# A change to a kernel

A Trainium2 kernel in Tile. Each change is traced through the code before it is run; then its result is given, and at the end why.

## The inputs

From the reference program:

~~~python
D_MODEL = 1024
BATCH = 1
SEQ = 512
DEPTH = 1
DEC_BATCH = 1
DEC_SEQ = 256
PAST_LEN = 128
N_HEADS = 8
QK_NOPE = 64
QK_ROPE = 32
V_HEAD = 64
Q_LORA = 384
KV_LORA = 256
ATTN_WIDTH = N_HEADS * V_HEAD
ROPE_THETA = 10000.0
Q_BLOCK = 128
ATTN_SCALE = (QK_NOPE + QK_ROPE) ** -0.5
CONV_CH = D_MODEL - ATTN_WIDTH
CONV_K = 31
CONV_PAD = (CONV_K - 1) // 2
IN_WIDTH = Q_LORA + KV_LORA + QK_ROPE + 2 * CONV_CH
MIX_WIDTH = ATTN_WIDTH + CONV_CH
D_FF = -(-8 * D_MODEL // (3 * 256)) * 256
EPS = 1e-6
kernel_name = "hymba_mla_conformer_encoder"
_first_inputs = setup_inputs
_narrow_inputs = setup_inputs
~~~

The reference program's inputs, by name, type and shape:

~~~text
x_prompt: float32 [1, 512, 1024]
x_sample: float32 [1, 256, 1024]
norm1_g: float32 [1, 1024]
w_in: float32 [1, 1024, 1696]
q_norm_g: float32 [1, 384]
w_uq: float32 [1, 384, 768]
kv_norm_g: float32 [1, 256]
w_ukv: float32 [1, 256, 1024]
dw_w: float32 [1, 31, 512]
dw_b: float32 [1, 512]
conv_ln_g: float32 [1, 512]
conv_ln_b: float32 [1, 512]
attn_out_g: float32 [1, 512]
conv_out_g: float32 [1, 512]
w_out: float32 [1, 1024, 1024]
norm2_g: float32 [1, 1024]
w_gate: float32 [1, 1024, 2816]
w_up: float32 [1, 1024, 2816]
w_down: float32 [1, 2816, 1024]
final_g: float32 [1024]
~~~

## The kernel

This version passes the check below. Parts that the changes do not touch are left out, as marked.

~~~python
import math
from contextlib import ExitStack
import numpy as np
import concourse.bass as bass
import concourse.tile as tile
from concourse import mybir
from concourse.masks import make_identity
from concourse._compat import with_exitstack
F32 = mybir.dt.float32
F32R = mybir.dt.float32r
BF16 = mybir.dt.bfloat16
AF = mybir.ActivationFunctionType
ALU = mybir.AluOpType
AX = mybir.AxisListType
PSUM = bass.MemoryType.PSUM
D = 1024
S0, S1 = 512, 256
T = S0 + S1
NB = T // 128
H, DN, DR, DV = 8, 64, 32, 64
DQ = DN + DR
QL, KL = 384, 256
CC = 512
KW = 31
PAD = 15
FF = 2816
NF = FF // 128
EPS = 1e-6
SCALE = DQ ** -0.5
C_G1, C_QG, C_KG, C_DW, C_DB, C_LG, C_LB, C_OG, C_COS, C_SIN = 0, 8, 11, 13, 137, 141, 145, 149, 157, 253
C_N = 349
RATE = {"A": 0.6, "B": 1.4, "C": 0.5, "D": 1.0, "S": 1.0, "F": 1.2}
SAMPLE_RATE = 0.2
TAPW = 4
# ... lines 35 to 51 left out
):
    nc = tc.nc
    ACT, DVE, POOL, PE = nc.scalar, nc.vector, nc.gpsimd, nc.tensor
    def pool(name, bufs=1, side="left", space=None, reuse="pool"):
        if space is None:
            cm = tc.tile_pool(name=name, bufs=bufs, side=side, reuse_waits=reuse)
        else:
            cm = tc.tile_pool(name=name, bufs=bufs, space=space, side=side, reuse_waits=reuse)
        es = ExitStack()
        p = es.enter_context(cm)
        return p, es.close
    cpool = ctx.enter_context(tc.tile_pool(name="cpool", bufs=1))
    small = ctx.enter_context(tc.tile_pool(name="small", bufs=4))
    stg = ctx.enter_context(tc.tile_pool(name="stg", bufs=4))
    arena = ctx.enter_context(tc.tile_pool(name="arena", bufs=1))
    dram = ctx.enter_context(tc.tile_pool(name="dram", bufs=1, space=bass.MemoryType.DRAM))
    NSA = 4608
    uid = [0]
    def nm(s):
        uid[0] += 1
        return f"{s}_{uid[0]}"
    def region(tag, cols, dtype):
        return arena.tile([128, cols], dtype, tag=tag, name=nm(tag))
    ra_ = region("ra", 12288, F32R)
    sas = [region(f"sa{i}", NSA, F32R) for i in range(2)]
    def load(src, cols):
        t = stg.tile([128, 1024], F32, tag="st", name=nm("st"))
        nc.sync.dma_start(t[:, :cols], src)
        return t
    last_act = [None]
    def split(dst_hi, dst_lo, src, scale=None):
        if scale is None:
            last_act[0] = ACT.copy(dst_hi, src)
            DVE.tensor_sub(dst_lo, src, dst_hi.bitcast(F32))
        else:
            ACT.activation(dst_hi, src, AF.Copy, scale=scale)
            DVE.scalar_tensor_tensor(dst_lo, src, scale, dst_hi.bitcast(F32), ALU.mult, ALU.subtract)
    def wsplit(wp, src, cols, scales=None):
        t = load(src, cols)
        hi, lo = wp(cols), wp(cols)
        if scales is None:
            split(hi, lo, t[:, :cols])
        else:
            n = cols // len(scales)
            for i, sc in enumerate(scales):
                sl = slice(i * n, (i + 1) * n)
                split(hi[:, sl], lo[:, sl], t[:, sl], sc)
        return hi, lo
    ident = cpool.tile([128, 128], F32, name="ident")
    make_identity(nc, ident)
    ones = cpool.tile([128, 128], F32, name="ones")
    DVE.memset(ones, 1.0)
    mhalf = cpool.tile([128, 8], F32, name="mhalf")
    DVE.memset(mhalf, -0.5)
    g1 = cpool.tile([128, 8], F32, name="g1")
    nc.scalar.dma_start(g1, cst[:, C_G1 : C_G1 + 8])
    c = cpool.tile([128, C_N], F32, name="c")
    r1 = cpool.tile([128, NB], F32, name="r1")
    r1sq = cpool.tile([128, NB], F32, name="r1sq")
    rsum = cpool.tile([128, NB, H], F32, name="rsum")
    asum = cpool.tile([128, NB, H], F32, name="asum")
    ngmx = cpool.tile([128, NB, H], F32, name="ngmx")
    fq = cpool.tile([128, NB], F32, name="fq")
    fms = cpool.tile([128, 2 * NB], F32, name="fms")
    def rpow(ms, scale, n, tag):
        v = small.tile([128, n], F32, tag=tag + "v", name=nm("v"))
        POOL.tensor_scalar(v, ms, scale, EPS, ALU.mult, ALU.add)
        r = small.tile([128, n], F32, tag=tag + "r", name=nm("r"))
        POOL.tensor_tensor(r, v, mhalf[:, :n], op=ALU.pow)
        return r
    SEQ = ((0, S0), (S0, S1))
    SB = ((0, 4), (4, 2))
    def rtiles(parts=128):
        at = {(0, 0): 0, (0, 1): 4096, (1, 0): 8192, (1, 1): 10240}
        return [
            [
                ra_[:parts, at[s, w] : at[s, w] + 8 * SEQ[s][1]].rearrange("p (k n) -> p k n", k=8)
                for w in range(2)
            ]
            for s in range(2)
        ]
    def sa(off, cols):
        i = off // NSA
        return sas[i][:, off - i * NSA : off - i * NSA + cols]
# ... lines 136 to 140 left out
    def wab(cols=1024):
        i = wturn[0] % 12
        wturn[0] += 1
        if i < 8:
            return sa(i // 4 * NSA + i % 4 * 1024, cols)
        return wab2.tile([128, cols], F32R, tag="w", name=nm("w"))
# ... lines 147 to 149 left out
    acc = [[accp.tile([128, n], F32, tag=f"acc{s}{i}", name=f"acc{s}{i}") for i in range(4)] for s, (_, n) in enumerate(SEQ)]
    u = [
        [up.tile([128, n + 2 * PAD], F32, tag=f"u{s}", name=f"u{s}{i}", bufs=4) for i in range(4)]
# ... lines 153 to 159 left out
    def conv_chunk(i, j):
        return wsplit(wab, wconv[i, j], 1024)
    ss = small.tile([128, NB], F32, tag="ss", name="ss")
    xr = [xrp.tile([128, D], F32, tag="xr", name=nm("xr"), bufs=2) for _ in range(NB)]
# ... lines 164 to 166 left out
    slab = [
        [acc[s][k // 2] if k % 2 else u[s][k // 2][:, PAD : PAD + n] for s, (_, n) in enumerate(SEQ)]
        for k in range(8)
    ]
    t0 = stg.tile([128, 1024], F32, tag="st", name=nm("st"))
    for k in range(8):
# ... lines 173 to 177 left out
        for s, (o, n) in enumerate(SEQ):
            (nc.scalar if k == 0 else nc.sync).dma_start(slab[k][s], xT[:, k, o : o + n])
        if k == 5:
            nc.sync.dma_start(c, cst)
# ... lines 182 to 191 left out
    rb = ta.tile([128, T], F32, name="rb")
    def build_rb():
        v1 = small.tile([128, NB], F32, tag="v1", name="v1")
        DVE.tensor_scalar(v1, ss, 1.0, EPS, ALU.mult, ALU.add)
        POOL.tensor_tensor(r1, v1, mhalf[:, :NB], op=ALU.pow)
        DVE.tensor_mul(r1sq, r1, r1)
        pr = [psA.tile([128, 512], F32, tag="p", name=nm("prb")) for _ in range(2)]
        for b in range(NB):
            dg = ta.tile([128, 128], F32, tag="dg", name=nm("dg"), bufs=3)
            DVE.tensor_scalar_mul(dg, ident, r1[:, b : b + 1])
            PE.matmul(pr[b // 4][:, (b % 4) * 128 : (b % 4 + 1) * 128], ones, dg, start=True, stop=True)
        for s, (o, n) in enumerate(SEQ):
            ACT.activation(rb[:, o : o + n], pr[s][:, :n], AF.Copy, scale=0.5)
    def conv_taps(i, s):
        w = lambda j: c[:, C_DW + i * KW + j : C_DW + i * KW + j + 1]
        n = SEQ[s][1]
        a, us = acc[s][i], u[s][i]
        ACT.activation(a, us[:, :n], AF.Identity, bias=c[:, C_DB + i : C_DB + i + 1], scale=w(0))
        for j in range(1, KW):
            yield n / 512, lambda j=j: DVE.scalar_tensor_tensor(a, us[:, j : j + n], w(j), a, ALU.mult, ALU.add)
    taps = [[], []]
    def next_tap(s):
        while taps[s]:
            g = taps[s].pop(0)
            nxt = next(g, None)
            if nxt is not None:
                taps[s].insert(min(TAPW - 1, len(taps[s])), g)
                return nxt
        return None
    pace = {"rate": 0.0, "due": 0.0, "s": SAMPLE_RATE}
    def tap_some(t):
        pace["due"] += t * (pace["rate"] if taps[0] else pace["rate"] * pace["s"])
        while pace["due"] > 0:
            nxt = next_tap(0) or next_tap(1)
            if nxt is None:
                pace["due"] = 0.0
                return
            cost, issue = nxt
            pace["due"] -= cost
            issue()
    def tap_all(s):
        while True:
            nxt = next_tap(s)
            if nxt is None:
                return
            nxt[1]()
    def pinned(ins):
        if pin[0]:
            tc.keep_in_program_order(ins)
    pin = [False]
    def mm(out, lhsT, rhs, start, stop):
        pinned(PE.matmul(out, lhsT, rhs, start=start, stop=stop))
        n = rhs.shape[-1]
        tap_some(n / 2400 * (4 if rhs.dtype == F32 else 1))
    pcs = {}
    pace["rate"] = RATE["A"]
    def glu(i):
        for s, (o, n) in enumerate(SEQ):
            t1 = ta.tile([128, 512], F32, tag="t1", name=nm("t1"), bufs=2)
            t2 = ta.tile([128, 512], F32, tag="t2", name=nm("t2"), bufs=2)
            DVE.tensor_mul(t1[:, :n], pcs[i][1][s], rb[:, o : o + n])
            ACT.activation(t1[:, :n], t1[:, :n], AF.Tanh)
            DVE.tensor_mul(t2[:, :n], pcs[i][0][s], rb[:, o : o + n])
            DVE.scalar_tensor_tensor(
                u[s][i][:, PAD : PAD + n], t1[:, :n], 1.0, t2[:, :n], ALU.add, ALU.mult
            )
            taps[s].append(conv_taps(i, s))
    WTN = [960] * 4 + [768] * 2
    wt_ch = []
    def wt_load():
        j = len(wt_ch)
        wt_ch.append(wsplit(wab, wtm[:, j * 960 : j * 960 + WTN[j]], WTN[j]))
    for i in range(4):
        pp = [psA.tile([128, 512], F32, tag="p", name=nm("pc")) for _ in range(3)]
        ps = [[pp[0], pp[2][:, :256]], [pp[1], pp[2][:, 256:]]]
        for k in range(8):
            hi, lo = wc[i, k // 4]
            if i == 1 and k == 6:
                build_rb()
                glu(0)
            if 0 < i < 3 and k % 4 == 3:
                wc[i + 1, k // 4] = conv_chunk(i + 1, k // 4)
            if i == 3 and k in (1, 3, 5, 6, 7):
                wt_load()
            if i > 1 and k == 1:
                glu(i - 1)
            for ag in range(2):
                o = (k % 4) * 256 + ag * 128
                for wt, w in ((hi, 0), (hi, 1), (lo, 0)):
                    for s in range(2):
                        mm(
                            ps[ag][s], wt[:, o : o + 128], hT[s][w][:, k, :],
                            start=(k == 0 and wt is hi and w == 0 and (s == 0 or ag == 0)),
                            stop=(k == 7 and wt is lo and (s == 0 or ag == 1)),
                        )
        pcs[i] = ps
# ... lines 288 to 291 left out
    def ring(p):
        return lambda cols: p.tile([128, cols], F32R, tag="w", name=nm("w"))
# ... lines 294 to 296 left out
    def wkv_load():
        kk = len(wkv)
        wkv.append(wsplit(ring(wkvp), wukv[:, kk, :], 1024, [c[:, C_KG + kk : C_KG + kk + 1]]))
    cq = [[cTp.tile([128, 3, n], F32R, name=f"cq{s}{w}") for w in range(2)] for s, (_, n) in enumerate(SEQ)]
    ck = [[cTp.tile([128, 2, n], F32R, name=f"ck{s}{w}") for w in range(2)] for s, (_, n) in enumerate(SEQ)]
    krope = cTp.tile([128, NB, DQ], F32, name="krope")
    POOL.memset(krope[:, :, :DN], 0.0)
    def rope(dst, src, b, n, tp):
        cs = c[:, None, C_COS + b * 16 : C_COS + (b + 1) * 16].to_broadcast([128, 2 * n, 16])
        sn = c[:, None, C_SIN + b * 16 : C_SIN + (b + 1) * 16].to_broadcast([128, 2 * n, 16])
        if tp is None:
            t_ = stg.tile([128, 1024], F32, tag="st", name=nm("st"))
# ... lines 309 to 312 left out
        else:
            tcs = tp.tile([128, n, 2, 16], F32, tag=f"rc{n}", name=nm("rc"), bufs=2)
            tsn = tp.tile([128, n, 2, 16], F32, tag=f"rs{n}", name=nm("rs"), bufs=2)
# ... lines 316 to 324 left out
    def loc(b):
        s = b // 4
        return s, slice((b % 4) * 128, (b % 4 + 1) * 128)
    def tm_mm(b, hook=None):
        pq = psA.tile([128, 512], F32, tag="p", name=nm("pq"))
        pt = psA.tile([128, 512], F32, tag="p", name=nm("pt"))
        s, bs = loc(b)
        for k in range(8):
            if k == 1 and hook:
                hook()
            jq, oq = cqw[k]
            jt, ot = tlw[k]
            for x, w in ((0, 0), (0, 1), (1, 0)):
                st, sp = (k == 0 and x == 0 and w == 0), (k == 7 and x == 1)
                ht = hT[s][x][:, k, bs]
                mm(pq[:, :QL], ht, wt_ch[jq][w][:, oq : oq + QL], start=st, stop=sp)
                mm(pt[:, :288], ht, wt_ch[jt][w][:, ot : ot + 288], start=st, stop=sp)
        ms = small.tile([128, 2], F32, tag="ms", name=nm("ms"))
        scr = tb_.tile([128, QL], BF16, tag="scr", name=nm("scr"), bufs=1)
        zq = tb_.tile([128, QL], F32, tag="zq", name=nm("zq"), bufs=2)
        zk = tb_.tile([128, KL], F32, tag="zk", name=nm("zk"), bufs=2)
        kr = tb_.tile([128, DR], F32, tag="kr", name=nm("kr"), bufs=2)
# ... lines 347 to 351 left out
        fk = small.tile([128, 1], F32, tag="fk", name=nm("fk"))
# ... lines 353 to 357 left out
    def tm_tr(b):
        zq, zk = zs.pop(b)
        s, bs = loc(b)
        p1 = psA.tile([128, 512], F32, tag="p", name=nm("ptq"))
        p2 = psA.tile([128, 512], F32, tag="p", name=nm("ptk"))
        for k in range(2):
            PE.transpose(p2[:, k * 128 : (k + 1) * 128], zk[:, k * 128 : (k + 1) * 128], ident)
        for k in range(3):
            PE.transpose(p1[:, k * 128 : (k + 1) * 128], zq[:, k * 128 : (k + 1) * 128], ident)
        split(ck[s][0][:, :, bs], ck[s][1][:, :, bs], p2[:, :256].rearrange("p (k n) -> p k n", k=2))
        split(cq[s][0][:, :, bs], cq[s][1][:, :, bs], p1[:, :384].rearrange("p (k n) -> p k n", k=3))
    for b in range(NB):
        tm_mm(b, (lambda: glu(3)) if b == 0 else None)
        if b == 0:
            ta_close()
# ... lines 373 to 379 left out
    def kr_up(s):
        b0, nb = SB[s]
        n = SEQ[s][1]
        pk = psA.tile([128, 512], F32, tag="p", name=nm("pkr"))
        for b in range(nb):
            PE.transpose(pk[:DQ, b * 128 : (b + 1) * 128], krope[:, b0 + b, :], ident)
        kh, kl = kT[s][0][DN:DQ], kT[s][1][DN:DQ]
        ACT.copy(kh[:, 0, :], pk[DN:DQ, :n])
        DVE.tensor_sub(kl[:, 0, :], pk[DN:DQ, :n], kh[:, 0, :].bitcast(F32))
    def kr_copy(s, h):
        if h < H:
            for t in kT[s]:
                ACT.copy(t[DN:DQ, h, :], t[DN:DQ, 0, :].bitcast(F32))
    def q_up(b):
        s, bs = loc(b)
        pp = [psA.tile([128, 512], F32, tag="p", name=nm("pqu")) for _ in range(2)]
        for kk in range(3):
            for x, w in ((0, 0), (0, 1), (1, 0)):
                for n in range(2):
                    mm(
                        pp[n][:, :384], cq[s][x][:, kk, bs], wq[kk][w][:, n * 384 : (n + 1) * 384],
                        start=(kk == 0 and x == 0 and w == 0), stop=(kk == 2 and x == 1),
                    )
        for n in range(2):
            ACT.activation(qt[b][:, n * 384 : (n + 1) * 384], pp[n][:, :384], AF.Copy, scale=fq[:, b : b + 1])
        if b >= 4:
            q_rope(b)
    def q_rope(b):
        qr = qt[b].rearrange("p (h d) -> p h d", h=H)[:, :, DN:]
        rope(qr, qr, b, H, None)
    def v_up(b):
        s, bs = loc(b)
        pv = psA.tile([128, 512], F32, tag="p", name=nm("pv"))
        for kk in range(2):
            for x, w in ((0, 0), (0, 1), (1, 0)):
                mm(
                    pv, ck[s][x][:, kk, bs], wkv[kk][w][:, 512:1024],
                    start=(kk == 0 and x == 0 and w == 0), stop=(kk == 1 and x == 1),
                )
        ACT.copy(vt[b], pv)
    def k_up(p, s):
        n = SEQ[s][1]
        pp = psA.tile([128, 512], F32, tag="p", name=nm("pku"))
        for kk in range(2):
            for w, x in ((0, 0), (0, 1), (1, 0)):
                mm(
                    pp[:, :n], wkv[kk][w][:, p * 128 : (p + 1) * 128], ck[s][x][:, kk, :],
                    start=(kk == 0 and w == 0 and x == 0), stop=(kk == 1 and w == 1),
                )
        hd = [(kT[s][0][:DN, 2 * p + j, :], kT[s][1][:DN, 2 * p + j, :], pp[j * DN : (j + 1) * DN, :n]) for j in range(2)]
        for hi, lo, src in hd:
            ACT.copy(hi, src)
        for hi, lo, src in hd:
            DVE.tensor_sub(lo, src, hi.bitcast(F32))
    for p in range(4):
        k_up(p, 0)
    wab_close()
    vp, v_close = pool("vp", side="right")
    qturn = [0]
    def wqt(cols):
        qturn[0] += 1
        return sa(4608 + (qturn[0] - 1) * 768, cols)
    vt = [vp.tile([128, H * DV], F32, tag=f"v{b}", name=f"vt{b}") for b in range(NB)]
    sas[0] = region("sa0", NSA, F32)
    qt = [sa(b * 768, 768) for b in range(NB)]
    wq = [wsplit(wqt, wuq[:, kk, :], 768, [c[:, C_QG + kk : C_QG + kk + 1]]) for kk in range(3)]
    for b in range(4):
        v_up(b)
        if b == 1:
            tm_tr(NB - 1)
    kr_up(0)
    q_up(0)
    for p in range(4):
        k_up(p, 1)
    kr_up(1)
    for b in (4, 5):
        v_up(b)
    for j, b in enumerate((4, 5, 1, 2, 3)):
        q_up(b)
        for h in (2 * j + 1, 2 * j + 2):
            kr_copy(1, h)
    wkvp_close()
    tb_close()
    cT_close()
    psA_close()
    pace["rate"] = RATE["D"]
    atp, at_close = pool("atp", reuse="tile")
    tmp, tmp_close = pool("tmp", reuse="tile")
    dp, dp_close = pool("dp", reuse="tile")
    xp, xp_close = pool("xp", side="right")
    psD, psD_close = pool("psD", space=PSUM, reuse="tile")
    psX, psX_close = pool("psX", space=PSUM, side="right", reuse="tile")
    TAGS = {
        "s": [(psD, "s", 1), (psX, "sx", 2), (psX, "sx", 2)],
        "t": [(psD, "t", 1), (psX, "tx", 1)],
        "o": [(psD, "o", 1)],
        "l": [(psD, "l", 1), (psX, "lx", 1)],
    }
    turn = {"s": 0, "t": 0, "o": 0, "l": 0}
    def pst(kind, name):
        ch = TAGS[kind]
        p, tag, bufs = ch[turn[kind] % len(ch)]
        turn[kind] += 1
        return p.tile([128, 512], F32, tag=tag, name=nm(name), bufs=bufs)
    attnT = [atp.tile([128, 4, n], F32, name=f"attnT{s}") for s, (_, n) in enumerate(SEQ)]
    rc = cpool.tile([128, NB], F32, name="rc")
    ra = cpool.tile([128, NB], F32, name="ra")
    def acc_cols(s, i, b=None):
        return acc[s][i] if b is None else acc[s][i][:, b * 128 : (b + 1) * 128]
    cz = {}
    def conv_ln(b):
        s = b // 4
        pt = pst("l", "pcl")
        for i in range(4):
            pinned(PE.transpose(pt[:, i * 128 : (i + 1) * 128], acc_cols(s, i, b % 4), ident))
        bst = small.tile([128, 6], F32, tag="bst", name=nm("bst"))
        mv = small.tile([128, 2], F32, tag="mv", name=nm("mv"))
        DVE.bn_stats(bst, pt)
        DVE.bn_aggr(mv, bst)
        rs = rpow(mv[:, 1:2], 1.0, 1, "ln")
        nmr = small.tile([128, 1], F32, tag="nmr", name=nm("nmr"))
        POOL.tensor_scalar(nmr, mv[:, 0:1], rs, -1.0, ALU.mult, ALU.mult)
        z = up.tile([128, CC], F32, tag="u0", name=nm("z"), bufs=4)
        ACT.activation(z, pt, AF.Identity, bias=nmr, scale=rs)
        cz[b] = z
    prcs = {}
    def conv_act1(s, i):
        b0, nb = SB[s]
        n = SEQ[s][1]
        pt = pst("l", "pca")
        for b in range(nb):
            pinned(PE.transpose(pt[:, b * 128 : (b + 1) * 128], cz[b0 + b][:, i * 128 : (i + 1) * 128], ident))
        if s == 0:
            yt = tmp.tile([128, 512], F32, tag="th", name=nm("yt"), bufs=3)
            th = tmp.tile([128, 512], F32, tag="th", name=nm("th"), bufs=3)
        else:
            h = slice(i % 2 * 256, i % 2 * 256 + 256)
            if i == 0:
                prcs["y"] = tmp.tile([128, 512], F32, tag="th", name=nm("yt"), bufs=3)
            if i % 2 == 0:
                prcs["h"] = tmp.tile([128, 512], F32, tag="th", name=nm("th"), bufs=3)
            yt, th = prcs["y"][:, h], prcs["h"][:, h]
        g, bb = c[:, C_LG + i : C_LG + i + 1], c[:, C_LB + i : C_LB + i + 1]
        ACT.activation(yt[:, :n], pt[:, :n], AF.Identity, bias=bb, scale=g)
        ACT.activation(th[:, :n], yt[:, :n], AF.Tanh, scale=0.5)
        d = acc_cols(s, i)
        DVE.scalar_tensor_tensor(d, th[:, :n], 1.0, yt[:, :n], ALU.add, ALU.mult)
        ACT.activation(th[:, :n], d, AF.Square, scale=0.5 * CC ** -0.5)
        prcs[s, i] = th
    def conv_act2(s, i):
        b0, nb = SB[s]
        if i == 0:
            prcs[s] = pst("o", "prc")
        pr, th = prcs[s], prcs.pop((s, i))
        for b in range(nb):
            mm(
                pr[:, 2 * b : 2 * b + 2], th[:, b * 128 : (b + 1) * 128], ones[:, :2],
                start=(i == 0 and b == 0), stop=(i == 3 and b == nb - 1),
            )
        if i < 3:
            return
        v = small.tile([128, 4], F32, tag="rcv", name=nm("rcv"))
        DVE.tensor_scalar(
            v[:, :nb], pr[:, : 2 * nb].rearrange("p (b two) -> p b two", two=2)[:, :, 0],
            1.0, EPS, ALU.mult, ALU.add,
        )
        bs = slice(b0, b0 + nb)
        POOL.tensor_tensor(rc[:, bs], v[:, :nb], mhalf[:, :nb], op=ALU.pow)
        POOL.tensor_scalar(rc[:, bs], rc[:, bs], 0.5, None, ALU.mult)
    zat = {}
    def attn_norm(b):
        attn_norm1(b)
        attn_norm2(b)
    def attn_norm1(b):
        s, bs = loc(b)
        pt = pst("l", "pan")
        for i in range(4):
            pinned(PE.transpose(pt[:, i * 128 : (i + 1) * 128], attnT[s][:, i, bs], ident))
        zat[b] = z = up.tile([128, CC], F32, tag="u0", name=nm("z"), bufs=4)
        DVE.tensor_mul(
            z.rearrange("p (h d) -> p h d", h=H),
            pt.rearrange("p (h d) -> p h d", h=H),
            rsum[:, b, :].unsqueeze(2).to_broadcast([128, H, DV]),
        )
    def attn_norm2(b):
        s, bs = loc(b)
        z = zat.pop(b)
        p2 = pst("l", "pcb")
        for i in range(4):
            pinned(PE.transpose(p2[:, i * 128 : (i + 1) * 128], z[:, i * 128 : (i + 1) * 128], ident))
        split(mT[s][0][:, :4, bs], mT[s][1][:, :4, bs], p2.rearrange("p (k n) -> p k n", k=4))
        ms = small.tile([128, 1], F32, tag="cms", name=nm("cms"))
        th = tmp.tile([128, CC], F32, tag="th", name=nm("th"), bufs=3)
        ACT.activation(th, z, AF.Square, scale=CC ** -0.5, accum_out=ms)
        v = small.tile([128, 1], F32, tag="crv", name=nm("v"))
        POOL.tensor_scalar(v, ms, 1.0, EPS, ALU.mult, ALU.add)
        POOL.tensor_tensor(ra[:, b : b + 1], v, mhalf[:, :1], op=ALU.pow)
    sas[1] = region("sa1", NSA, F32)
    PT_ = [sa(NSA + i * 512, 512) for i in (8,)]
    PT_ += [dp.tile([128, 512], F32, tag=f"PT{i}", name=f"PT{i}") for i in range(7)]
    ptile = [0]
    def pt_tile():
        ptile[0] += 1
        return PT_[(ptile[0] - 1) % 8]
    units = [(1, (2 * p, 2 * p + 1)) for p in range(H // 2)] + [(0, (h,)) for h in range(H)]
    qTs, Ps, PTs = {}, {}, {}
    pturn = [0]
    def st_q(un):
        s, hs = units[un]
        b0, nb = SB[s]
        pt = pst("t", "ptq")
        for j, h in enumerate(hs):
            for b in range(nb):
                o = (j * nb + b) * 128
                PE.transpose(pt[:DQ, o : o + 128], qt[b0 + b][:, h * DQ : (h + 1) * DQ], ident)
        qh = dp.tile([DQ, 512], F32R, tag="qh", name=nm("qh"), bufs=2)
        ql = dp.tile([DQ, 512], F32R, tag="ql", name=nm("ql"), bufs=2)
        split(qh, ql, pt[:DQ, :])
        qTs[un] = qh, ql
    def st_s(un):
        s, hs = units[un]
        b0, nb = SB[s]
        n = SEQ[s][1]
        m = len(hs)
        qh, ql = qTs.pop(un)
        Ps[un] = []
        for b in range(nb):
            ps = pst("s", "pss")
            P = sa(NSA + (pturn[0] % 8) * 512, 512)
            pturn[0] += 1
            for j, h in enumerate(hs):
                q_ = slice((j * nb + b) * 128, (j * nb + b + 1) * 128)
                js = slice(j * n, (j + 1) * n)
                kh, kl = kT[s][0][:, h, :], kT[s][1][:, h, :]
                mm(ps[:, js], qh[:, q_], kh, start=True, stop=False)
                mm(ps[:, js], qh[:, q_], kl, start=False, stop=False)
                mm(ps[:, js], ql[:, q_], kh, start=False, stop=True)
            mx = ngmx[:, b0 + b, hs[0] : hs[0] + m]
            DVE.tensor_reduce(mx, ps.rearrange("p (j n) -> p j n", j=m), AX.X, ALU.max, negate=True)
            for j, h in enumerate(hs):
                js = slice(j * n, (j + 1) * n)
                ACT.activation(
                    P[:, js], ps[:, js], AF.Exp,
                    bias=ngmx[:, b0 + b, h : h + 1], accum_out=asum[:, b0 + b, h : h + 1],
                )
            Ps[un].append(P)
    def st_t(un):
        s, hs = units[un]
        nb = SB[s][1]
        n = SEQ[s][1]
        P = Ps.pop(un)
        PTs[un] = []
        for kt in range(nb):
            pt = pst("t", "ptp")
            for j in range(len(hs)):
                for b in range(nb):
                    o = (j * nb + b) * 128
                    PE.transpose(pt[:, o : o + 128], P[b][:, j * n + kt * 128 : j * n + (kt + 1) * 128], ident)
            PT = pt_tile()
            ACT.copy(PT, pt)
            PTs[un].append(PT)
    def st_v(un):
        s, hs = units[un]
        b0, nb = SB[s]
        n = SEQ[s][1]
        p = hs[-1] // 2
        po = pst("o", "po")
        for kt in range(nb):
            for j in range(2):
                h = 2 * p + j
                PT = PTs[un - 1 + j][kt] if s == 0 else PTs[un][kt][:, j * n : (j + 1) * n]
                mm(
                    po[j * DV : (j + 1) * DV, :n], vt[b0 + kt][:, h * DV : (h + 1) * DV], PT,
                    start=(kt == 0), stop=(kt == nb - 1),
                )
        ACT.copy(attnT[s][:, p, :], po[:, :n])
    def unit_step(i):
        if i < 4:
            kr_copy(0, 2 * i + 1)
            kr_copy(0, 2 * i + 2)
        if i + 1 < len(units):
            st_q(i + 1)
        if i < len(units):
            st_s(i)
        if i >= 1:
            st_t(i - 1)
            s, hs = units[i - 1]
            if hs[-1] % 2 == 1:
                st_v(i - 1)
            if hs[-1] == H - 1:
                bs = slice(SB[s][0], SB[s][0] + SB[s][1])
                DVE.reciprocal(rsum[:, bs, :], asum[:, bs, :])
    x1 = {}
    xall = xp.tile([128, NB * D], F32, name="xall")
    def load_x(b):
        x1[b] = xall[:, b * D : (b + 1) * D]
        nc.sync.dma_start(x1[b], xtok[b * 128 : (b + 1) * 128, :])
    def mtiles(off):
        return [
            [
                ra_[:, off[s] + w * 4 * n : off[s] + (w + 1) * 4 * n].rearrange("p (k n) -> p k n", k=4)
                for w in range(2)
            ]
            for s, (_, n) in enumerate(SEQ)
        ]
    mT = mtiles((0, 4096))
    cvT = mtiles((8192, 6144))
    def conv_split(s):
        for k in range(4):
            split(cvT[s][0][:, k, :], cvT[s][1][:, k, :], acc[s][k])
    def og(k):
        return c[:, C_OG + k : C_OG + k + 1]
    def conv_w(o):
        sas[o] = region(f"sa{o}", NSA, F32R)
        at = iter([o * 4608 + i * 1024 for i in range(4)])
        return [wsplit(lambda cols: sa(next(at), cols), wout[o, kp], 1024, [og(2 * kp), og(2 * kp + 1)]) for kp in (2, 3)]
    def out_mm(p, b, t, w):
        s, bs = loc(b)
        for k in range(4):
            wk = w(k)
            for x, y_ in ((0, 0), (0, 1), (1, 0)):
                mm(p, t[s][x][:, k, bs], wk[y_], start=(k == 0 and x == 0 and y_ == 0), stop=(k == 3 and x == 1))
    def out_add(p, b, o, f):
        xs = x1[b][:, o * 512 : (o + 1) * 512]
        DVE.scalar_tensor_tensor(xs, p, f[:, b : b + 1], xs, ALU.mult, ALU.add)
    def out_conv(b, o, wc_, p):
        def w(k):
            return [t[:, (k % 2) * 512 : (k % 2 + 1) * 512] for t in wc_[k // 2]]
        out_mm(p, b, cvT, w)
        out_add(p, b, o, rc)
    def oc(b, o):
        out_conv(b, o, wc1 if o else wc0, pst("s", "pe"))
    st_q(0)
    for i in range(len(units) + 1):
        unit_step(i)
        if i < 3:
            pin[0] = True
            for b in (2 * i, 2 * i + 1) if i < 2 else ():
                q_rope(b)
            pin[0] = False
        if i == LN0:
            tap_all(0)
            pace["s"] = 1.0
            pin[0] = True
            conv_ln(0)
            conv_ln(1)
            pin[0] = False
        elif i == LN0 + 1:
            conv_ln(2)
            conv_ln(3)
        elif i == LN0 + 2:
            for k in range(4):
                conv_act1(0, k)
                conv_act2(0, k)
            for b in range(NB):
                load_x(b)
        elif i == LN0 + 4:
            attn_norm(4)
            attn_norm(5)
            conv_split(0)
        elif i == LN0 + 7:
            wc0 = conv_w(0)
    oc(0, 0)
    oc(1, 0)
    wc1 = conv_w(1)
    pin[0] = True
    TAGS["l"] += TAGS["t"]
    TAGS["s"].append(TAGS["o"][0])
    attn_norm1(0)
    attn_norm1(1)
    oc(2, 0)
    attn_norm2(0)
    attn_norm2(1)
    attn_norm1(2)
    attn_norm1(3)
    oc(3, 0)
    attn_norm2(2)
    attn_norm2(3)
    TAGS["s"].pop()
    oc(0, 1)
    tap_all(1)
    oc(1, 1)
    conv_ln(4)
    conv_ln(5)
    oc(2, 1)
    for k in range(4):
        conv_act1(1, k)
    oc(3, 1)
    for k in range(4):
        conv_act2(1, k)
    conv_split(1)
    psX_close()
    psD_close()
    ps8, ps8_close = pool("ps8", space=PSUM, reuse="tile")
    def in_turn(tiles):
        at = [0]
        def take(*_):
            at[0] += 1
            return tiles[(at[0] - 1) % len(tiles)]
        return take
    bank = in_turn([ps8.tile([128, 512], F32, tag=f"g{i}", name=f"bank{i}") for i in range(8)])
    for b in (4, 5):
        out_conv(b, 0, wc0, bank("pe"))
        out_conv(b, 1, wc1, bank("pe"))
    dp_close()
    tmp_close()
    at_close()
    u_close()
    acc_close()
    rawp, raw_close = pool("rawp", reuse="tile")
    wp2, wp2_close = pool("wp2", side="right", reuse="tile")
    et, et_close = pool("et", side="right", reuse="tile")
    g2 = et.tile([128, D], F32, tag="g2", name="g2")
    nc.sync.dma_start(g2, rows[0:1, :].to_broadcast([128, D]))
    HT = 384
    def blk(t, i):
        return t[:, i * 1536 : (i + 1) * 1536].rearrange("p (k n) -> p k n", k=4)
    wxp, wx_close = pool("wxp", reuse="tile")
    wring = in_turn([wp2.tile([128, 512], F32R, tag=f"w{i}", name=f"wr{i}") for i in range(16)])
    vring = in_turn(vt)
    sring = in_turn([stg.tile([128, 1024], F32, tag="st", name=f"sr{i}") for i in range(4)])
    def w2(cols=512):
        return wring()[:, :cols]
    def v_tile(cols=512):
        return vring()[:, :cols]
    def load_t(src, cols):
        t = sring()
        nc.sync.dma_start(t[:, :cols], src)
        return t
    raw = [[rawp.tile([128, 4, HT], F32, tag=f"b{i}{j}", name=f"b{i}{j}") for j in range(2)] for i in range(2)]
    B11, B21, B22 = [[blk(sas[(2 * i + w) // 3], (2 * i + w) % 3) for w in range(2)] for i in range(3)]
    T2, T4, T3, T1 = [[blk(ra_, 2 * i + w) for w in range(2)] for i in range(4)]
    parts = {(0, 0): B11, (1, 0): B21, (1, 1): B22}
    x1d = [dram.tile([128, D], F32, name=f"x1d{b}") for b in range(NB)]
    def attn_w(o):
        ws = []
        for kp in range(2):
            t = load_t(wout[o, kp], 1024)
            for i in range(2):
                hi, lo = w2(), w2()
                split(hi, lo, t[:, i * 512 : (i + 1) * 512], og(2 * kp + i))
                ws.append((hi, lo))
        return ws
    def out_attn(b, o, w):
        p = bank("pa")
        out_mm(p, b, mT, lambda k: w[k])
        out_add(p, b, o, ra)
    sqs = {}
    def x1_norm(b):
        ms = small.tile([128, 2], F32, tag="nms", name=nm("nms"))
        halves = [slice(q * 512, (q + 1) * 512) for q in range(2)]
        sqs[b] = sq = [v_tile() for q in range(2)]
        for q in range(2):
            junk = et.tile([128, 512], BF16, tag="jk", name=nm("jk"))
            ACT.activation(junk, x1[b][:, halves[q]], AF.Square, scale=1.0 / 32.0, accum_out=ms[:, q : q + 1])
            DVE.tensor_mul(sq[q], x1[b][:, halves[q]], g2[:, halves[q]])
        nc.sync.dma_start(x1d[b], x1[b])
        v = small.tile([128, 1], F32, tag="nmv", name=nm("nmv"))
        POOL.tensor_scalar(v, ms[:, 0:1], ms[:, 1:2], EPS, ALU.add, ALU.add)
        r = small.tile([128, 1], F32, tag="nmr2", name=nm("nmr2"))
        POOL.tensor_tensor(r, v, mhalf[:, :1], op=ALU.pow)
        DVE.tensor_scalar_mul(sq[1], sq[1], r)
        ACT.activation(sq[0], sq[0], AF.Copy, scale=r)
    def x1_turn(b):
        th, bs = b // 3, slice((b % 3) * 128, (b % 3 + 1) * 128)
        sq = sqs.pop(b)
        for q in range(2):
            pt = bank("pft")
            for k in range(4):
                pinned(PE.transpose(pt[:, k * 128 : (k + 1) * 128], sq[q][:, k * 128 : (k + 1) * 128], ident))
            src = pt.rearrange("p (k n) -> p k n", k=4)
            ACT.copy(raw[q][th][:, :, bs], src)
            if (q, th) in parts:
                h, l = parts[q, th]
                split(h[:, :, bs], l[:, :, bs], src)
    def t_blocks(i):
        bs = slice(i * 128, (i + 1) * 128)
        return bs, [raw[q][h][:, :, bs] for q, h in ((0, 0), (0, 1), (1, 0), (1, 1))]
    def t_sums(i):
        bs, (b11, b12, b21, b22) = t_blocks(i)
        t = v_tile().rearrange("p (k n) -> p k n", k=4)
        DVE.tensor_sub(t, b22, b12)
        split(T3[0][:, :, bs], T3[1][:, :, bs], t)
        DVE.tensor_sub(b12, b11, b12)
        split(T1[0][:, :, bs], T1[1][:, :, bs], b12)
        DVE.scalar_tensor_tensor(b22, b12, -1.0, b22, ALU.mult, ALU.subtract)
        DVE.tensor_add(b21, b22, b21)
    def t_split2(i):
        bs, (b11, b12, b21, b22) = t_blocks(i)
        split(T2[0][:, :, bs], T2[1][:, :, bs], b22)
        split(T4[0][:, :, bs], T4[1][:, :, bs], b21)
    x_pair = in_turn([xall[:, i * 768 : (i + 1) * 768].rearrange("p (t n) -> p t n", t=2) for i in range(8)])
    def wpair(src):
        hi, lo = w2(), w2()
        split(hi, lo, src)
        return hi, lo
    def prod(w, t, name):
        p = bank(name)[:, :HT]
        for k in range(4):
            ks = slice(k * 128, (k + 1) * 128)
            for i, j in ((0, 0), (0, 1), (1, 0)):
                mm(
                    p, w[i][:, ks], t[j][:, k, :],
                    start=(k == 0 and i == 0 and j == 0), stop=(k == 3 and i == 1),
                )
        return p
    KA, KB = slice(0, 512), slice(512, 1024)
    units_g = {}
    def g_m1(f, g, w=None):
        units_g[f] = A = x_pair()
        ACT.copy(A[:, 0, :], prod(w or wpair(g[:, KA]), B11, "m1"))
    def g_m2(f, g, w=None):
        m1, c11 = units_g[f][:, 0, :], units_g[f][:, 1, :]
        DVE.tensor_add(c11, prod(w or wpair(g[:, KB]), B21, "m2"), m1)
        ACT.activation(c11, c11, AF.Silu)
        if f < NFILL:
            nc.sync.dma_start(filld[f], units_g[f])
    def g_rest(f, g, u, m2):
        A = units_g[f]
        if f < NFILL:
            A = x_pair()
            nc.sync.dma_start(A, filld[f])
        m1, sg = A[:, 0, :], A[:, 1, :]
        Bt, Ct = x_pair(), x_pair()
        if f >= NP:
            At = x_pair()
            nc.sync.dma_start(At, actd[f - NP])
        v3, c22, v2, c12 = Bt[:, 0, :], Bt[:, 1, :], Ct[:, 0, :], Ct[:, 1, :]
        s1, s2, s3, s4 = [v_tile() for _ in range(4)]
        DVE.tensor_add(s1, u[:, KA], u[:, KB])
        DVE.tensor_add(s2, g[:, KA], s1)
        DVE.tensor_add(s3, g[:, KA], u[:, KA])
        DVE.tensor_add(s4, g[:, KB], s2)
        if f == 0:
            p5 = prod(wpair(s1), T1, "p5")
            p7 = prod(wpair(s3), T3, "p7")
            DVE.tensor_add(v2, prod(wpair(s2), T2, "p6"), m1)
        else:
            DVE.tensor_add(v2, prod(wpair(s2), T2, "p6"), m1)
            p5 = prod(wpair(s1), T1, "p5")
# ... lines 920 to 929 left out
        if f < NP:
# ... lines 931 to 934 left out
            nc.sync.dma_start(sumd[2][f], v2)
        else:
            i = f - NP
            a12, a22 = act1[:, i, 0, :], act1[:, i, 1, :]
# ... lines 939 to 947 left out
    NP = NF // 2
    NFILL = 8
    filld = [dram.tile([128, 2, HT], F32, name=f"filld{f}") for f in range(NFILL)]
    sumd = [[dram.tile([128, HT], F32, name=f"sumd{i}_{f}") for f in range(NP)] for i in range(4)]
    actd = [dram.tile([128, 2, HT], F32, name=f"actd{f}") for f in range(NP)]
    wa = [attn_w(o) for o in range(2)]
    wx = [wxp.tile([128, 512], F32R, name=f"wx{i}") for i in range(2)]
    def both(b):
        for o in range(2):
            out_attn(b, o, wa[o])
        x1_norm(b)
# ... lines 959 to 967 left out
    def gs_load(f):
        if f < NFILL:
            gs[f] = load_t(wgu[f, 0], 1024)
    def prep(f):
        if f < NFILL:
            gw[f] = [wpair(gs[f][:, ks]) for ks in (KA, KB)]
# ... lines 974 to 984 left out
    prep(1)
    behind = {0: lambda: t_sums(2), 1: lambda: t_sums(0), 2: lambda: t_split2(1), 3: lambda: t_split2(2), 4: lambda: t_split2(0)}
    for f in range(NFILL):
        gs_load(f + 3)
# ... lines 989 to 1000 left out
    act1 = kp_.tile([128, NP, 2, HT], F32, name="act1")
# ... lines 1002 to 1011 left out
    NQ = (NP + 1) // 2
    ADD, SUB = ALU.add, ALU.subtract
    def w_load(i, j, q):
        n = min(2, NP - 2 * q)
        t = sring().rearrange("p (f c) -> p f c", f=2)
        src = wdn[i * NP + 2 * q : i * NP + 2 * q + n, :, j * 512 : (j + 1) * 512]
        nc.sync.dma_start(t[:, :n, :], src.rearrange("f p c -> p f c"))
        return t
    def a_load(q, srcs, a=None):
        if a is None:
            a = aring()
        for f, i in pairs(q):
            nc.sync.dma_start(a[:, i, :], srcs[f])
        return a
    def pairs(q):
        return [(f, f - 2 * q) for f in range(2 * q, min(2 * q + 2, NP))]
    def h_mm(p, f, b, al, wl):
        for x, y_ in ((0, 0), (0, 1), (1, 0)):
            mm(
                p, al[x][:, b * 128 : (b + 1) * 128], wl[y_],
                start=(f == 0 and x == 0 and y_ == 0), stop=(f == NP - 1 and x == 1),
            )
    def h_one(ps, f, a, w):
        al = [w2(HT) for _ in range(2)]
        split(al[0], al[1], a)
        wl = wpair(w)
        for b in range(3):
            h_mm(ps[b], f, b, al, wl)
    def x_half(b, o):
        return x1[b][:, o * 512 : (o + 1) * 512]
    def h_add1(p, b, o, op=ADD):
        xs = x_half(b, o)
        DVE.tensor_tensor(xs, xs, p, op=op)
    def h_adds(ps, th, o, op=ADD):
        return [lambda b=b: h_add1(ps[b], 3 * th + b, o, op) for b in range(3)]
    def m_adds(ps):
        return [lambda b=b: DVE.tensor_add(ms_[b], ps[b], ms_[b]) for b in range(3)]
    def fins(th, o):
        return [lambda b=b: fin_half(b, o) for b in range(3 * th, 3 * th + 3)]
    def banks(name):
        return [bank(name) for _ in range(3)]
    def fin_half(b, o):
        xs = x_half(b, o)
        ACT.activation(junk_, xs, AF.Square, scale=1.0 / 32.0, accum_out=fms[:, 2 * b + o : 2 * b + o + 1])
        DVE.tensor_mul(xs, xs, fg[o])
        if o:
            fin_eps(b)
    fme = {}
    def fin_eps(b):
        fme[b] = small.tile([128, 1], F32, tag="fme", name=nm("fme"), bufs=NB)
        POOL.tensor_scalar(fme[b], fms[:, 2 * b + 1 : 2 * b + 2], 1.0, EPS, ALU.mult, ALU.add)
    def finish(b, last=None):
        r = small.tile([128, 1], F32, tag="fmr", name=nm("fmr"))
        v = small.tile([128, 1], F32, tag="fmv", name=nm("fmv"))
# ... lines 1066 to 1077 left out
        for o in range(2):
            xs = x_half(b, o)
            if o:
                DVE.tensor_scalar_mul(xs, xs, r)
            else:
                ACT.activation(xs, xs, AF.Copy, scale=r)
            nc.sync.dma_start(y[b * 128 : (b + 1) * 128, o * 512 : (o + 1) * 512], xs)
    NS = 2
# ... lines 1086 to 1095 left out
    for q in range(NQ):
        a = first[q][0] if q < NS else rest[q - NS]
        for f, i in pairs(q):
            h_one(ps, f, a[:, i, :], first[q][1][:, i, :] if q < NS else tw[f])
        if q == NS:
            for b in range(NB):
# ... lines 1102 to 1104 left out
    def m1_copy(ps):
        for b in range(3):
            ACT.copy(ms_[b], ps[b])
    m1_out = [lambda ps=ps: m1_copy(ps)] + h_adds(ms_, 0, 0)
    def product(name, row, sums, combine, out):
        ps = banks(name)
        for q in range(NQ):
            w = w_load(*row, q)
            a = a_load(q, sums) if sums else None
            for f, i in pairs(q):
                h_one(ps, f, a[:, i, :] if sums else act1[:, f, 1, :], combine(q, f, i, w[:, i, :]))
                if f >= 3:
                    for step in out[2 * f - 6 : 2 * f - 4]:
                        step()
        return ps
    def t1(q, f, i, w):
        if q < NS:
            if i == 0:
                first[q] = w_load(0, 0, q)
            DVE.tensor_sub(tw[f], first[q][:, i, :], w)
        else:
            DVE.tensor_sub(tw[f], tw[f], w)
        return tw[f]
    def t2(q, f, i, w):
        DVE.scalar_tensor_tensor(tw[f], tw[f], -1.0, w, ALU.mult, SUB)
        return tw[f]
    def t3(q, f, i, w):
        DVE.scalar_tensor_tensor(w, tw[f], -1.0, w, ALU.mult, SUB)
        return w
    def t4(q, f, i, w):
        DVE.tensor_add(w, tw[f], w)
        return w
    ps = product("p5", (0, 1), sumd[0], t1, m1_out)
    ps = product("p6", (1, 1), sumd[1], t2, h_adds(ps, 0, 1) + h_adds(ps, 1, 1))
    ps = product("p3", (1, 1), sumd[3], lambda q, f, i, w: w, m_adds(ps) + h_adds(ms_, 0, 1))
    ps = product("p7", (0, 0), sumd[2], t3, h_adds(ps, 0, 1) + fins(0, 1))
    ps = product("p4", (1, 0), None, t4, m_adds(ps) + h_adds(ms_, 1, 1) + fins(1, 1) + h_adds(ms_, 1, 0))
# ... lines 1142 to 1146 left out
    for q in range(NQ):
        w = w_load(1, 0, q)
        for f, i in pairs(q):
# ... lines 1150 to 1152 left out
            with tc.issue_after(behind_p4):
                split(wl[f][0], wl[f][1], w[:, i, :])
    pm = [bank("hd") for _ in range(4)]
    for f in range(NP):
        for b in range(2):
# ... lines 1158 to 1162 left out
    lms = small.tile([128, 1], F32, tag="lms", name="lms")
    for h in range(2):
# ... lines 1165 to 1174 left out
        ACT.activation(
            junk_[:, :256], xs, AF.Square, scale=1.0 / 32.0, accum_out=lms if h else fms[:, 4:5]
        )
        if h == 0:
# ... lines 1179 to 1186 left out
def _layout(v):
# ... lines 1188 to 1219 left out
    ang = pos[:, None] * inv[None, :]
    tb = lambda m: m.astype(f).reshape(NB, 128, 16).transpose(1, 0, 2).reshape(128, NB * 16)
    col = lambda g, n: g.reshape(n, 128).T
    dw = v["dw_w"][0].reshape(KW, 4, 128).transpose(2, 1, 0).reshape(128, 4 * KW)
    a["cst"] = np.concatenate(
# ... lines 1225 to 1241 left out
_NAMES = ["xT", "xtok", "wconv", "wtm", "wuq", "wukv", "wout", "wgu", "wdn", "cst", "rows"]
def kernel(**inputs):
# ... lines 1244 to 1247 left out
    args = [
        nc.dram_tensor(n, arrays[n].shape, mybir.dt.from_np(arrays[n].dtype), kind="ExternalInput").ap()
        for n in _NAMES
    ]
    out = nc.dram_tensor("y", (T, D), F32, kind="ExternalOutput").ap()
# ... lines 1253 to 1258 left out
~~~

## The check

Each version is built for the chip and then run in the instruction-level simulator with its race detector on. The run must end, and the outputs must be finite and agree with the reference within bounds. A version can fail by a data race, a semaphore race, a deadlock, NaN or inf, wrong values, a read of memory that it has not written, or a refusal by the build. The simulator fills memory that was never written with NaN and refuses most reads of bytes that still belong to an earlier tile. Tile gives a tile its slot at its first write; tiles of one tag take their slots in the order in which the code first writes them, while other ready work may be reordered; a deadlock over slots is found when the kernel is built.

## Change 1, to the kernel above

~~~diff
--- before.py
+++ after.py
@@ -525,19 +525,18 @@
         d = acc_cols(s, i)
         DVE.scalar_tensor_tensor(d, th[:, :n], 1.0, yt[:, :n], ALU.add, ALU.mult)
         ACT.activation(th[:, :n], d, AF.Square, scale=0.5 * CC ** -0.5)
-        prcs[s, i] = th
+        if i == 0:
+            prcs[s, 0] = th
+        else:
+            sq0 = prcs[s, 0][:, :n]
+            DVE.tensor_add(sq0, sq0, th[:, :n])
     def conv_act2(s, i):
-        b0, nb = SB[s]
-        if i == 0:
-            prcs[s] = pst("o", "prc")
-        pr, th = prcs[s], prcs.pop((s, i))
-        for b in range(nb):
-            mm(
-                pr[:, 2 * b : 2 * b + 2], th[:, b * 128 : (b + 1) * 128], ones[:, :2],
-                start=(i == 0 and b == 0), stop=(i == 3 and b == nb - 1),
-            )
         if i < 3:
             return
+        b0, nb = SB[s]
+        pr, th = pst("o", "prc"), prcs.pop((s, 0))
+        for b in range(nb):
+            mm(pr[:, 2 * b : 2 * b + 2], th[:, b * 128 : (b + 1) * 128], ones[:, :2], start=(b == 0), stop=(b == nb - 1))
         v = small.tile([128, 4], F32, tag="rcv", name=nm("rcv"))
         DVE.tensor_scalar(
             v[:, :nb], pr[:, : 2 * nb].rearrange("p (b two) -> p b two", two=2)[:, :, 0],
@@ -702,10 +701,10 @@
     def out_add(p, b, o, f):
         xs = x1[b][:, o * 512 : (o + 1) * 512]
         DVE.scalar_tensor_tensor(xs, p, f[:, b : b + 1], xs, ALU.mult, ALU.add)
+    def conv_k(wc_):
+        return lambda k: [t[:, (k % 2) * 512 : (k % 2 + 1) * 512] for t in wc_[k // 2]]
     def out_conv(b, o, wc_, p):
-        def w(k):
-            return [t[:, (k % 2) * 512 : (k % 2 + 1) * 512] for t in wc_[k // 2]]
-        out_mm(p, b, cvT, w)
+        out_mm(p, b, cvT, conv_k(wc_))
         out_add(p, b, o, rc)
     def oc(b, o):
         out_conv(b, o, wc1 if o else wc0, pst("s", "pe"))
@@ -741,33 +740,37 @@
             wc0 = conv_w(0)
     oc(0, 0)
     oc(1, 0)
-    wc1 = conv_w(1)
     pin[0] = True
     TAGS["l"] += TAGS["t"]
     TAGS["s"].append(TAGS["o"][0])
     attn_norm1(0)
     attn_norm1(1)
+    wc1 = conv_w(1)
     oc(2, 0)
     attn_norm2(0)
     attn_norm2(1)
+    oc(3, 0)
+    tap_all(1)
+    TAGS["s"].pop()
+    oc(0, 1)
+    conv_ln(4)
+    conv_ln(5)
+    oc(1, 1)
     attn_norm1(2)
     attn_norm1(3)
-    oc(3, 0)
+    for k in range(4):
+        conv_act1(1, k)
+    oc(2, 1)
     attn_norm2(2)
     attn_norm2(3)
-    TAGS["s"].pop()
-    oc(0, 1)
-    tap_all(1)
-    oc(1, 1)
-    conv_ln(4)
-    conv_ln(5)
-    oc(2, 1)
-    for k in range(4):
-        conv_act1(1, k)
     oc(3, 1)
+    conv_split(1)
+    p40 = pst("s", "pe")
+    out_mm(p40, 4, cvT, conv_k(wc0))
     for k in range(4):
         conv_act2(1, k)
-    conv_split(1)
+    out_add(p40, 4, 0, rc)
+    oc(4, 1)
     psX_close()
     psD_close()
     ps8, ps8_close = pool("ps8", space=PSUM, reuse="tile")
@@ -778,9 +781,8 @@
             return tiles[(at[0] - 1) % len(tiles)]
         return take
     bank = in_turn([ps8.tile([128, 512], F32, tag=f"g{i}", name=f"bank{i}") for i in range(8)])
-    for b in (4, 5):
-        out_conv(b, 0, wc0, bank("pe"))
-        out_conv(b, 1, wc1, bank("pe"))
+    out_conv(5, 0, wc0, bank("pe"))
+    out_conv(5, 1, wc1, bank("pe"))
     dp_close()
     tmp_close()
     at_close()
~~~

### Trace

1. The hunks in order.
 - `conv_act1`: the square of i=0 is kept in `prcs[s, 0]`. For i=1..3 a DVE add folds `th` into it. Tag "th" (3 slots in `tmp`).
 - `conv_act2`: returns for i<3. At i=3 it takes one "o" bank and issues nb matmuls instead of 4·nb.
 - `conv_k`: the closure is lifted out of `out_conv`.
 - Tail order: `wc1 = conv_w(1)` (region "sa1") comes after two `attn_norm1`. `tap_all(1)`, `conv_ln(4/5)` and `conv_act1(1,k)` move earlier. `attn_norm1/2(2,3)` and `conv_split(1)` move relative to them. Block 4 of the conv output moves to the "s" banks (`p40`, `oc(4,1)`). Tags "u0", "th", "l", "s", "o".
 - After `ps8`: only block 5 remains, so the bank turn advances by 2 instead of 4.

2. Does the summed square equal the old accumulation? Before, column 2b summed over i the products th_i^T·ones. Now `sq0` = th_0+th_1+th_2+th_3 and one product with `ones` follows, which is the same sum over 512 channels, and the scale 0.5·CC^-0.5 sits inside each Square. For s=1, n=256: `th` is `prcs["h"][:, h]`, i=0 takes columns 0:256 and i=1 takes 256:512 of the same tile. `prcs[1,0][:, :256]` is thus columns 0:256, and i=1's Square writes only 256:512. At i=2 a fresh "h" tile is taken, so the sum is not overwritten. The values hold.

3. Are the flags of the new matmuls sound? For s=0, b=0 has start and writes columns 0:2; b=1..3 write 2:4, 4:6, 6:8 without start, with stop at b=3. The Trainium skill's PSUM page says the first matmul clears the bits of the whole bank over the written quadrants, and a later one without it overwrites where the bit is clear. All outputs span 128 partitions, so the three later ones overwrite. For s=1, b=0,1 do the same. `DVE.tensor_scalar` reads columns 0, 2, 4, 6, all written. This closes.

4. Can the "th" tag run out of its 3 slots in s=0? k=0: yt0, th0; th0 now lives until `conv_act2(0,3)`. k=1: yt1 takes the third slot; th1 takes yt0's slot, free after the DVE `d` write. k=2: yt2 is the fifth tile. A slot fixed as index mod 3 would be th0's, held by matmuls that themselves need th2 and th3, and that would be a cycle. The scheduler, however, allocates from a free pool, each tile released when its own accessors are done. yt1 is free after its `d` write and th1 after its add into `sq0`, so yt2 and th2 have two slots. k=3 repeats with yt2 and th2. Live peak: th0 + yt + th = 3. It fits exactly, given free-pool allocation.

5. The same tag in s=1: `attn_norm2(0/1)` squares come first and are released after one ACT write each. Then y, h0, h2 fill three slots. Then `attn_norm2(2)` and `(3)` need slots before `conv_act2(1,3)` frees h0. y's last reader is the i=3 `scalar_tensor_tensor`; h2's last is the i=3 add. Neither depends on `attn_norm2(2/3)`, so one or two slots come free. No wait points forward.

6. The "u0" tag, 4 slots: the order of z is a0, a1 (`attn_norm1`), c4, c5 (`conv_ln`), a2, a3. a0 and a1 end with `attn_norm2(0/1)`, issued before c4. So c4, c5, a2, a3 live together: four. c4 and c5 end with `conv_act1(1,3)`, whose transposes do not need a2 or a3 consumed. Earlier holders: the `cz[0..3]` ended with `conv_act1(0,3)`, and the z of blocks 4 and 5 ended in `attn_norm(4/5)`. Peak 4 of 4, no cycle.

7. The "l" banks, pinned PE order: `TAGS["l"] += TAGS["t"]` gives four one-bank tags. a2's `pt` needs a "u0" slot from a0 or a1, released by PE and ACT work earlier in order. The `conv_act1` banks need y and the h tiles, already shown free. `attn_norm2(2)` transposes z a2, written earlier. Every wait goes backwards.

8. Are the data ready in the new order? `tap_all(1)` stands before `conv_ln(4)`, which transposes `acc[1][i]`; the fewer `mm` calls of `conv_act2` only shift how many taps are left for it. `conv_act1(1,i)` then rewrites `acc[1][i]` after those transposes, a tracked hazard. `conv_split(1)` follows all four `conv_act1` and reads final `acc[1]`; `conv_act2` does not touch acc. cvT[1] spans columns 6144:8192 of `ra_`; mT[0] is 0:4096, mT[1] is 4096:6144, cvT[0] is 8192:12288. They are disjoint.

9. `conv_w(1)`: `region("sa1", NSA, F32R)` takes the one slot after the old F32 tile with P and PT_[0]. Its last readers are `st_t` and `st_v` of the last units, before `oc(0,0)`. First use of `wc1` is `oc(0,1)`, after the load; `oc(2,0)` and `oc(3,0)` use `wc0` in sa0. Offsets 4608..4608+4·1024 lie within 4608 columns. Closed.

10. `p40`: `pst("s")` after `TAGS["s"].pop()` comes from "s" or "sx". `conv_act2(1,3)` takes "o", last used by `po`, `prc` of s=0 or an earlier `oc`, all drained. `out_add(p40, 4, 0, rc)` reads `rc[:, 4]`, written by POOL in the `conv_act2` just before it in code. `oc(4,1)` also reads it. `x1[4]` was loaded at `LN0 + 2`. Each (b, o) still gets one conv addition: blocks 0–3 by `oc`, 4 by these two, 5 by `out_conv`. None is missing or doubled.

11. The bank turn: every later user shifts by two modulo 8, so relative distances between held banks are unchanged, and the first writes into g0.. still follow the close of `psX` and `psD`. The left-out lines that may use `bank` are not judged. `DVE.tensor_add(sq0, sq0, th)` has three F32 SBUF operands at partition 0, which is legal and starts in one quadrant.

12. Weighing: no fault followed. The riskiest accesses are the writes of yt2 and th2 in `conv_act1(0,2)` while th0 stays live; they are closed by free-pool allocation, by the `d` write of i=1, which ends yt1, and by `DVE.tensor_add(sq0, sq0, th[:, :n])`, which ends th1. The remaining doubt is the exact fit of "th" and "u0". The forecast is a pass.

Verdict before the run: it passes the check (chance of passing: 78 in 100).

### Result

The version passed the check. It also gave the right result on a Trainium2 chip.

## Why change 1 passed

A near version read memory that it had not written, or went out of bounds:

~~~text
RuntimeError: Attempt to read data for sbuf tensor rc_1739 (id: 179) accessed memory that's uninitialized
~~~

From that version to this one:

~~~diff
--- before.py
+++ after.py
@@ -702,8 +702,8 @@
         xs = x1[b][:, o * 512 : (o + 1) * 512]
         DVE.scalar_tensor_tensor(xs, p, f[:, b : b + 1], xs, ALU.mult, ALU.add)
+    def conv_k(wc_):
+        return lambda k: [t[:, (k % 2) * 512 : (k % 2 + 1) * 512] for t in wc_[k // 2]]
     def out_conv(b, o, wc_, p):
-        def w(k):
-            return [t[:, (k % 2) * 512 : (k % 2 + 1) * 512] for t in wc_[k // 2]]
-        out_mm(p, b, cvT, w)
+        out_mm(p, b, cvT, conv_k(wc_))
         out_add(p, b, o, rc)
     def oc(b, o):
@@ -766,7 +766,9 @@
     oc(3, 1)
     conv_split(1)
-    oc(4, 0)
+    p40 = pst("s", "pe")
+    out_mm(p40, 4, cvT, conv_k(wc0))
     for k in range(4):
         conv_act2(1, k)
+    out_add(p40, 4, 0, rc)
     oc(4, 1)
     psX_close()
~~~

The easiest place to break was the early start on block 4. `conv_split(1)` completes `cvT[1]`, so `out_mm(p40, 4, cvT, conv_k(wc0))` may run at once. But its addition multiplies by `f[:, b : b + 1]`, that is `rc[:, 4:5]`. Columns 4 and 5 of `rc` are first written in `conv_act2(1, 3)`, by `POOL.tensor_tensor(rc[:, bs], ...)` with `bs` 4:6; `conv_act2(0, 3)` writes only 0:4.

This version therefore holds the product in `p40` and places `out_add(p40, 4, 0, rc)` after the loop over `conv_act2(1, k)`. `oc(4, 1)` comes later still.

The near version called `oc(4, 0)` before that loop, and `oc` ends in `out_add`. Its read of column 4 thus preceded every write of it in the code, so there was no earlier write to depend on. The message names an sbuf tensor `rc_1739` as uninitialized, which fits that read; the column is inferred from the code. The refusal is the simulator's rule; which line writes first comes from the code.

The other risk, the summed squares, holds because `prcs[s, 0]` stays live until the single matmul group, and the i=1..3 adds all precede `conv_act2(s, 3)` in the code.

The trace in hindsight. Step 10 decided it: it found that `rc[:, 4]` is written "by POOL in the `conv_act2` just before it in code" and that `oc(4,1)` reads it later too. That is the access the near version broke.

Step 12 ranked the "th" tile as the riskiest access; the near run puts the weight on `rc` instead, which step 10 had already closed. The pass settles the exact fits of "th" (3 slots) and "u0" (4 slots) in steps 4 to 6 for this build. Step 4 rested on free-pool allocation, and step 11 left users of `bank` in left-out lines unjudged.

To carry over. When a matmul and its scaled accumulation are moved ahead of other work, trace the scale's column separately from the matmul operands: here `cvT[1]` was ready before `rc[:, 4]`, so only `out_mm` could move in front of `conv_act2(1, k)`.
